# A change to a kernel

A Trainium2 kernel in Tile for eight cores. Each change is traced through the code before it is run; then its result is given, and at the end why.

## The reference

~~~python
import math
import jax, jax.numpy as jnp
from jax import lax
import numpy as np
D_MODEL = 1024
BATCH = 1
SEQ = 1024
DEPTH = 1
DEC_BATCH = 1
DEC_SEQ = 1024
PAST_LEN = 128
MIX_W = D_MODEL
POOL_W = MIX_W // 2
N_POOL = 4
POOL_GROUP = POOL_W // N_POOL
POOL_WINDOWS = (2, 4, 8, 16)
HEAD_DIM = 64
N_HEADS = (MIX_W - POOL_W) // HEAD_DIM
N_KV = 2
GROUP = N_HEADS // N_KV
Q_W = N_HEADS * HEAD_DIM
KV_W = N_KV * HEAD_DIM
IN_W = POOL_W + Q_W + 2 * KV_W
AX_DIM = HEAD_DIM // 2
ROPE_THETA = 10000.0
GRID_W = 64
Q_BLOCK = 128
D_FF = ((8 * D_MODEL // 3 + 255) // 256) * 256
PLE_DIM = 256
EPS = 1e-6
kernel_name = "hybrid_pool_gqa_axial_encoder"
def rms_norm(x, g):
    xf = x.astype(jnp.float32)
    y = xf * lax.rsqrt(jnp.mean(xf * xf, axis=-1, keepdims=True) + EPS)
    return (y * g.astype(jnp.float32)).astype(x.dtype)
def axial_rope_tables(seq):
    rows = seq // GRID_W
    row = jnp.repeat(jnp.arange(rows, dtype=jnp.float32), GRID_W)
    col = jnp.tile(jnp.arange(GRID_W, dtype=jnp.float32), rows)
    inv = 1.0 / (ROPE_THETA ** (jnp.arange(0, AX_DIM, 2, dtype=jnp.float32) / AX_DIM))
    ang = jnp.concatenate([row[:, None] * inv, col[:, None] * inv], axis=-1)
    return jnp.cos(ang), jnp.sin(ang)
def apply_rope(x, cos, sin):
    xf = x.astype(jnp.float32).reshape(*x.shape[:-1], HEAD_DIM // 2, 2)
    x0, x1 = xf[..., 0], xf[..., 1]
    c = cos[None, :, None, :]
    s = sin[None, :, None, :]
    out = jnp.stack([x0 * c - x1 * s, x0 * s + x1 * c], axis=-1)
    return out.reshape(x.shape).astype(x.dtype)
def pool_mixer(u, pool_w, pool_scale):
    B, S, _ = u.shape
    uf = u.astype(jnp.float32).reshape(B, S, N_POOL, POOL_GROUP)
    cs = jnp.concatenate([jnp.zeros((B, 1, N_POOL, POOL_GROUP), jnp.float32),
                          jnp.cumsum(uf, axis=1)], axis=1)
    t = jnp.arange(S)
    outs = []
    for g, w in enumerate(POOL_WINDOWS):
        lo = jnp.clip(t - w // 2, 0, S - 1)
        hi = jnp.clip(t + (w - 1 - w // 2), 0, S - 1)
        win = cs[:, hi + 1, g] - cs[:, lo, g]
        cnt = (hi - lo + 1).astype(jnp.float32)[None, :, None]
        outs.append(win / cnt - uf[:, :, g])
    m = jnp.stack(outs, axis=2).astype(u.dtype)
    y = jnp.einsum('bsgc,gcd->bsgd', m, pool_w)
    return y.reshape(B, S, POOL_W) * pool_scale
def block_attention(q, k, v):
    B, S, _, _ = q.shape
    nblk = S // Q_BLOCK
    scale = 1.0 / math.sqrt(HEAD_DIM)
    qb = q.reshape(B, nblk, Q_BLOCK, N_KV, GROUP, HEAD_DIM).transpose(1, 0, 2, 3, 4, 5)
    def one_block(qblk):
        s = jnp.einsum('bqkgd,bskd->bkgqs', qblk, k, preferred_element_type=jnp.float32) * scale
        p = jax.nn.softmax(s, axis=-1).astype(v.dtype)
        return jnp.einsum('bkgqs,bskd->bqkgd', p, v)
    o = lax.map(one_block, qb)
    return o.transpose(1, 0, 2, 3, 4, 5).reshape(B, S, Q_W)
def encoder_layer(x, p, ln_mix_pre, ln_mix_post, w_in, pool_w, pool_scale, q_norm, k_norm, w_out,
                  ln_ffn_pre, ln_ffn_post, w_gate, w_up, w_down, w_ple_proj, w_ple_gate, b_ple_gate):
    B, S, _ = x.shape
    cos, sin = axial_rope_tables(S)
    h = rms_norm(x, ln_mix_pre)
    z = h @ w_in
    u = z[..., :POOL_W]
    q = z[..., POOL_W:POOL_W + Q_W].reshape(B, S, N_HEADS, HEAD_DIM)
    k = z[..., POOL_W + Q_W:POOL_W + Q_W + KV_W].reshape(B, S, N_KV, HEAD_DIM)
    v = z[..., POOL_W + Q_W + KV_W:].reshape(B, S, N_KV, HEAD_DIM)
    pool_out = pool_mixer(u, pool_w, pool_scale)
    q = apply_rope(rms_norm(q, q_norm), cos, sin)
    k = apply_rope(rms_norm(k, k_norm), cos, sin)
    attn_out = block_attention(q, k, v)
    mix = jnp.concatenate([pool_out, attn_out], axis=-1) @ w_out
    x = x + rms_norm(mix, ln_mix_post)
    h = rms_norm(x, ln_ffn_pre)
    f = (jax.nn.silu(h @ w_gate) * (h @ w_up)) @ w_down
    x = x + rms_norm(f, ln_ffn_post)
    e = p @ w_ple_proj
    g = jax.nn.sigmoid((x @ w_ple_gate + b_ple_gate).astype(jnp.float32)).astype(x.dtype)
    return x + e * g
def setup_float32(seed: int = 0) -> dict:
    key = jax.random.key(0)
    ks = jax.random.split(key, 24)
    f32 = jnp.float32
    def nrm(k, shape, scale):
        return jax.random.normal(k, shape, f32) * scale
    def gain(k, shape):
        return 1.0 + 0.05 * jax.random.normal(k, shape, f32)
    return {
        "x_prompt": nrm(ks[0], (BATCH, SEQ, D_MODEL), 1.0),
        "x_sample": nrm(ks[1], (DEC_BATCH, DEC_SEQ, D_MODEL), 1.0),
        "p_prompt": nrm(ks[2], (DEPTH, BATCH, SEQ, PLE_DIM), 1.0),
        "p_sample": nrm(ks[3], (DEPTH, DEC_BATCH, DEC_SEQ, PLE_DIM), 1.0),
        "ln_mix_pre": gain(ks[4], (DEPTH, D_MODEL)),
        "ln_mix_post": gain(ks[5], (DEPTH, D_MODEL)),
        "w_in": nrm(ks[6], (DEPTH, D_MODEL, IN_W), D_MODEL ** -0.5),
        "pool_w": nrm(ks[7], (DEPTH, N_POOL, POOL_GROUP, POOL_GROUP), POOL_GROUP ** -0.5),
        "pool_scale": gain(ks[8], (DEPTH, POOL_W)),
        "q_norm": gain(ks[9], (DEPTH, HEAD_DIM)),
        "k_norm": gain(ks[10], (DEPTH, HEAD_DIM)),
        "w_out": nrm(ks[11], (DEPTH, MIX_W, D_MODEL), MIX_W ** -0.5),
        "ln_ffn_pre": gain(ks[12], (DEPTH, D_MODEL)),
        "ln_ffn_post": gain(ks[13], (DEPTH, D_MODEL)),
        "w_gate": nrm(ks[14], (DEPTH, D_MODEL, D_FF), D_MODEL ** -0.5),
        "w_up": nrm(ks[15], (DEPTH, D_MODEL, D_FF), D_MODEL ** -0.5),
        "w_down": nrm(ks[16], (DEPTH, D_FF, D_MODEL), D_FF ** -0.5),
        "w_ple_proj": nrm(ks[17], (DEPTH, PLE_DIM, D_MODEL), PLE_DIM ** -0.5),
        "w_ple_gate": nrm(ks[18], (DEPTH, D_MODEL, D_MODEL), D_MODEL ** -0.5),
        "b_ple_gate": nrm(ks[19], (DEPTH, D_MODEL), 0.02),
    }
def reference_float32(x_prompt, x_sample, p_prompt, p_sample, ln_mix_pre, ln_mix_post, w_in, pool_w, pool_scale,
              q_norm, k_norm, w_out, ln_ffn_pre, ln_ffn_post, w_gate, w_up, w_down,
              w_ple_proj, w_ple_gate, b_ple_gate):
    def trunk(x, p):
        for i in range(DEPTH):
            x = encoder_layer(x, p[i], ln_mix_pre[i], ln_mix_post[i], w_in[i], pool_w[i], pool_scale[i],
                              q_norm[i], k_norm[i], w_out[i], ln_ffn_pre[i], ln_ffn_post[i],
                              w_gate[i], w_up[i], w_down[i], w_ple_proj[i], w_ple_gate[i], b_ple_gate[i])
        return x
    y_prompt = trunk(x_prompt, p_prompt)
    y_sample = trunk(x_sample, p_sample)
    return (y_prompt, y_sample)
_drawn_inputs = setup_float32
def setup_float32(seed=0):
    import zlib
    import numpy as np
    out = dict(_drawn_inputs(seed))
    spreads = {}
    factors = {'q_norm': 8.0, 'k_norm': 8.0, 'b_ple_gate': 29.053}
    for name, (base, spread) in spreads.items():
        noise = np.random.default_rng([zlib.crc32(name.encode()), seed]).standard_normal(out[name].shape)
        drawn = base * np.exp(spread * noise) if base else spread * noise
        out[name] = __import__('jax').numpy.asarray(drawn.astype(out[name].dtype))
    for name, factor in factors.items():
        out[name] = (out[name] * factor).astype(out[name].dtype)
    return out
def setup_inputs():
    return {k: jnp.asarray(v).astype(jnp.bfloat16) for k, v in setup_float32(0).items()}
def reference(**inputs):
    out = reference_float32(**{k: v.astype(jnp.float32) for k, v in inputs.items()})
    return jax.tree.map(lambda v: v.astype(jnp.bfloat16), out)
~~~

## The kernel

This version passes the check below. Parts that the changes do not touch are left out, as marked.

~~~python
import contextlib
import types
import numpy as np
import concourse.bass as bass
import concourse.tile as tile
from concourse import mybir
from concourse.libnrt import PhysicalAddress, get_dma_mask_from_physical, logical_to_physical_core_id
from concourse.libnrt import TRN2_NUM_CORES_PER_NODE as NODE
BF = mybir.dt.bfloat16
F16 = mybir.dt.float16
F32 = mybir.dt.float32
ALU = mybir.AluOpType
ACT = mybir.ActivationFunctionType
AX = mybir.AxisListType
_SHARD = ("core_a", "core_b", "hbm")
EPS = 1e-6
WINDOWS = (2, 4, 8, 16)
MSCALE = 256.0
def input_shard_spec():
    return {
        "p_prompt": (None, None, _SHARD, None),
        "p_sample": (None, None, _SHARD, None),
    }
def _tables():
# ... lines 25 to 46 left out
    return rope, cnt.reshape(8, 512), mask.reshape(8, 32, 1)
def _route(logical, node_id_4):
    phys = [logical_to_physical_core_id(lg, node_id_4, trn_type="TRN2") for lg in (logical, logical - logical % 8)]
    return phys[1], get_dma_mask_from_physical(*phys)
def routes(arm):
    lg, node = arm.logical % NODE, arm.node_id_4
    first = lg - lg % 8
    total = sum(bin(_route(first + r, node)[1]).count("1") for r in range(1, 8))
    return (*_route(lg, node), total)
SAME_ARMS = [_route(lg, 0) for lg in range(NODE)] == [_route(lg, 1) for lg in range(NODE)]
def kernel(tc, ins, outs):
# ... lines 58 to 63 left out
    id16_d = nc.inline_tensor(np.eye(128, dtype=np.float16), name="ident_tab")
    xs = [ins["x_prompt"], ins["x_sample"]]
    ps = [ins["p_prompt"], ins["p_sample"]]
    w_in, w_out = ins["w_in"][0], ins["w_out"][0]
    w_gate, w_up, w_down = ins["w_gate"][0], ins["w_up"][0], ins["w_down"][0]
    w_pg, w_pp = ins["w_ple_gate"][0], ins["w_ple_proj"][0]
    ET = mybir.EngineType
    pid = nc.partition_id()
    with contextlib.ExitStack() as stack, (
        tc.sbuf_pool(name="wr", bufs=8)) as wr, (
        tc.sbuf_pool(name="cst", bufs=1)) as cst, (
        tc.sbuf_pool(name="act", bufs=1)) as act, (
        tc.sbuf_pool(name="tmp", bufs=2)) as tmp, (
        tc.psum_pool(name="ps", bufs=1)) as ps_pool, (
        tc.manual_schedule(engines={ET.PE, ET.SP, ET.Activation, ET.DVE, ET.Pool})):
        ph1 = stack.enter_context(contextlib.ExitStack())
        p1 = ph1.enter_context(tc.sbuf_pool(name="p1", bufs=1))
        def pbank(shape, dt=F32, tag="st", bufs=3):
            return ps_pool.tile(shape, dt, name="ps_" + tag, tag=tag, bufs=bufs)
        phS = stack.enter_context(contextlib.ExitStack())
        psS = phS.enter_context(tc.psum_pool(name="psS", bufs=1))
        def pbig(shape, dt=F32):
            return psS.tile(shape, dt, name="ps_s", tag="s", bufs=2)
        warm = cst.tile([128, 512], BF, name="warm")
        nc.vector.memset(warm[:], 0.0)
        wps = pbig([128, 2, 512])
        for i in range(9):
            nc.tensor.matmul(wps[:, 0, :], lhsT=warm[:, 0:128], rhs=warm[:], start=True, stop=True)
        nc.scalar.preload_act_table(ACT.Exp)
        x_sb = act.tile([128, 2, 1024], BF, name="x_sb")
        for t in range(2):
            nc.sync.dma_start(out=x_sb[:, t, :], in_=xs[t][0, bass.ds(pid * 128, 128), :])
        id16 = cst.tile([128, 128], F16, name="id16")
        nc.scalar.dma_start(out=id16[:], in_=id16_d[:, :])
        g8 = cst.tile([8, 2, 128], BF, name="g8")
        nc.scalar.dma_start(out=g8[:, 0, :], in_=ins["ln_mix_pre"][0].rearrange("(a b) -> a b", a=8))
        qkn = cst.tile([128, 2, 64], BF, name="qkn")
        nc.scalar.dma_start(out=qkn[:, 0, :], in_=ins["k_norm"][0].partition_broadcast(128))
        rope = cst.tile([128, 128], F32, name="rope")
        nc.scalar.dma_start(out=rope[:], in_=rope_d[bass.ds(pid * 128, 128), :])
        xh_sb = tmp.tile([128, 1024], BF, name="xh_sb", tag="h", bufs=2)[0:32, :]
        why = "pid is in range(8)"
        left = nc.s_assert_within((pid > 0) * (pid * 128 - 8), 0, 1016, skip_runtime_bounds_check_because=why)
        right = nc.s_assert_within((pid < 7) * (pid * 128 + 128), 0, 1016, skip_runtime_bounds_check_because=why)
        for t in range(2):
            nc.gpsimd.dma_start(out=xh_sb[t * 16:t * 16 + 8, :], in_=xs[t][0, bass.ds(left, 8), :])
            nc.gpsimd.dma_start(out=xh_sb[t * 16 + 8:t * 16 + 16, :], in_=xs[t][0, bass.ds(right, 8), :])
        hmask = cst.tile([32, 1], F32, name="hmask")
        nc.gpsimd.dma_start(out=hmask[:], in_=mask_d[bass.ds(pid * 32, 32), :])
        def wtile(src, ncols, pool=None, bufs=None):
            pool = pool or wr
            t_ = pool.tile([128, 4096], BF, name="wr", tag="wr")
            v = t_[:, 0:src.shape[1] * ncols].rearrange("p (a n) -> p a n", n=ncols)
            d = nc.sync.dma_start(out=v, in_=src)
            return v, d
        w_in_r = w_in.rearrange("(ko p) n -> p ko n", p=128)
        wkv, _ = wtile(w_in_r[:, :, 1024:1280], 256)
        kaug = p1.tile([65, 8, 2, 2, 128], F16, name="kaug")
        icnt = p1.tile([128, 4, 128], F16, name="icnt")
        nc.sync.dma_start(out=qkn[:, 1, :], in_=ins["q_norm"][0].partition_broadcast(128))
        wq = wr.tile([128, 4096], BF, name="wr", tag="wr").rearrange("p (a n) -> p a n", n=512)
        for hf in range(2):
            nc.sync.dma_start(out=wq[:, 4 * hf:4 * hf + 4, :], in_=w_in_r[:, 4 * hf:4 * hf + 4, 512:1024])
        nc.sync.dma_start(out=kaug[64:65].rearrange("o r g t k -> o (r g t k)"), in_=ones_d[:, :])
        nc.sync.dma_start(out=icnt[:].rearrange("p a b -> p (a b)"), in_=cnt_d[bass.ds(pid, 1), :].flatten().partition_broadcast(128))
        p_sb = p1.tile([128, 2, 256], BF, name="p_sb")
        for t in range(2):
            nc.sync.dma_start(out=p_sb[:, t, :], in_=ps[t][0, 0])
        wu, _ = wtile(w_in_r[:, :, 0:512], 512)
        nc.sync.dma_start(out=g8[:, 1, :], in_=ins["ln_ffn_pre"][0].rearrange("(a b) -> a b", a=8))
        ones = cst.tile([128, 128], F16, name="ones")
        nc.vector.memset(ones[:], 1.0)
        onesb = cst.tile([1, 128], BF, name="onesb")
        nc.vector.memset(onesb[:], 1.0)
        mhalf = cst.tile([128, 8], F32, name="mhalf")
        nc.vector.memset(mhalf[:], -0.5)
        vaug = p1.tile([128, 8, 2, 2, 65], BF, name="vaug")
        mine_v = p1.tile([128, 2, 2, 65], BF, name="mine_v")
        nc.vector.memset(mine_v[:, :, :, 64:65], 1.0)
        idb = cst.tile([128, 128], BF, name="idb")
        nc.vector.tensor_copy(idb[:], id16[:])
        def vtile():
            return tmp.tile([128, 16], F32, name="var", tag="var", bufs=4)
        def sstile():
            return tmp.tile([128, 2], F32, name="ss", tag="ss", bufs=6)
        def square(src, acc, parts=128):
            junk = tmp.tile([128, 1024], BF, name="junk", tag="junk", bufs=1)[0:parts, 0:src.free_size()]
            nc.scalar.activation(junk, src, ACT.Square, accum_out=acc)
        def power(v, parts=128, n=1):
            r = tmp.tile([128, 8], F32, name="rstd", tag="rstd", bufs=6)[0:parts, 0:n]
            nc.gpsimd.tensor_tensor(out=r, in0=v, in1=mhalf[0:parts, 0:n], op=ALU.pow)
            return r
        def mean_eps(ss, eps):
            v = vtile()
            nc.vector.tensor_scalar(out=v[:, 0:1], in0=ss[:, 0:1], scalar1=1.0 / 1024, scalar2=eps, op0=ALU.mult, op1=ALU.add)
            nc.vector.scalar_tensor_tensor(out=v[:, 1:2], in0=ss[:, 1:2], scalar=1.0 / 1024, in1=v[:, 0:1], op0=ALU.mult, op1=ALU.add)
            return v[:, 1:2]
        hT = p1.tile([128, 8, 2, 144], F16, name="hT")
        gT = cst.tile([128, 2, 8], F32, name="gT")
        def gain_T(i):
            pg8 = pbank([128, 8], BF)
            nc.tensor.transpose(pg8[:], g8[:, i, :], idb[0:8, 0:8])
            nc.vector.tensor_copy(gT[:, i, :], pg8[:])
        def x_T(t):
            pt = [pbank([128, 4, 128], BF) for _ in range(2)]
            for k in range(8):
                nc.tensor.transpose(pt[k // 4][:, k % 4, :], x_sb[:, t, k * 128:(k + 1) * 128], idb[:])
            for hf in range(2):
                ks = slice(hf * 4, hf * 4 + 4)
                if t and hf:
                    for k in range(4, 8):
                        nc.scalar.activation(hT[:, k, t, 8:136], pt[1][:, k - 4, :], ACT.Copy, scale=gT[:, 0, k:k + 1])
                else:
                    nc.vector.tensor_tensor(out=hT[:, ks, t, 8:136], in0=pt[hf][:], in1=gT[:, 0, ks].unsqueeze(2).to_broadcast([128, 4, 128]), op=ALU.mult)
        gain_T(0)
        ssx = sstile()
# ... lines 180 to 183 left out
        epsx = cst.tile([128, 2], F32, name="epsx")
        vx = vtile()[:, 0:2]
        nc.vector.tensor_scalar(out=vx, in0=ssx[:], scalar1=1.0 / 1024, scalar2=EPS, op0=ALU.mult, op1=ALU.add)
        nc.vector.tensor_scalar(out=epsx[:], in0=vx, scalar1=EPS, scalar2=None, op0=ALU.mult)
        rx = power(vx, n=2)
        def table(i, sc):
            C = cst.tile([128, 64], F32, name=f"C{i}")
            S = cst.tile([128, 64], F32, name=f"S{i}")
            gn = qkn[:, i, :]
            nc.vector.scalar_tensor_tensor(out=C[:], in0=gn, scalar=sc, in1=rope[:, 0:64], op0=ALU.mult, op1=ALU.mult)
            gp = gn.rearrange("p (i two) -> p i two", two=2)
            Sv = S[:].rearrange("p (i two) -> p i two", two=2)
            rv = rope[:, 64:128].rearrange("p (i two) -> p i two", two=2)
            for a in range(2):
                nc.vector.scalar_tensor_tensor(out=Sv[:, :, a], in0=gp[:, :, 1 - a], scalar=sc, in1=rv[:, :, a], op0=ALU.mult, op1=ALU.mult)
            return C, S
        def rope_square(src, na, nb):
            n = na * nb
            sq = tmp.tile([128, 512], F32, name="sq", tag="t2k", bufs=5)
            nc.scalar.activation(sq[:, 0:n * 64].rearrange("p (a b d) -> p a b d", a=na, d=64), src, ACT.Square)
            return sq
        def rope_norm(src, sq, na, nb, tab, eps_ap, out, eng):
            C, S = tab
# ... lines 207 to 209 left out
            V = nc.vector
            def v4(t_):
                return t_[:, 0:n * 64].rearrange("p (a b d) -> p a b d", a=na, d=64)
            def h4(ap, a):
                return ap.rearrange("p a b (i two) -> p a b i two", two=2)[:, :, :, :, a]
            ss = tmp.tile([128, 16], F32, name="ssh", tag="ssh", bufs=3)
            t1 = tmp.tile([128, 512], F32, name="t1", tag="t2k", bufs=5)
            t2 = tmp.tile([128, 512], F32, name="t2", tag="t2k", bufs=5)
            def bc(ap, shape):
                return ap.unsqueeze(1).unsqueeze(1).to_broadcast(shape)
# ... lines 220 to 232 left out
        mine_k = p1.tile([128, 2, 128], F16, name="mine_k")
        mine_ka = p1.tile([64, 2, 2, 128], F16, name="mine_ka")
        every = p1.tile([128, 8, 2, 128], F16, name="every")
# ... lines 236 to 239 left out
        kro = tmp.tile([128, 2, 2, 64], F16, name="kro", tag="kro", bufs=1)
# ... lines 241 to 245 left out
        qT = p1.tile([128, 2, 4, 128], F16, name="qT")
        qaug = p1.tile([65, 2, 2, 2, 2, 128], F16, name="qaug")
        pqs = [None, None]
        def q_proj(t, k0, k1):
            if k0 == 0:
                pqs[t] = pbig([128, 2, 512])
            for k in range(k0, k1):
                nc.tensor.matmul(pqs[t][:, 0, :], lhsT=hT[:, k, t, 8:136], rhs=wq[:, k, :], start=(k == 0), stop=(k == 7))
        def q_view(t):
            return pqs[t][:, 0, :].rearrange("p (a h d) -> p a h d", a=1, d=64)
        def q_norm(t, sq, eng):
            qro = tmp.tile([128, 4, 2, 64], F16, name="qro", tag="qro", bufs=2)
            rope_norm(q_view(t), sq, 1, 8, tab_q, epsx[:, t:t + 1], qro[:].rearrange("p j g d -> p g j d"), eng)
            return qro
        def rope_norm_pool(src, sq):
            G = nc.gpsimd
            C, S = tab_q
            S2 = S[:].rearrange("p (i two) -> p i two", two=2)
            qro = tmp.tile([128, 4, 2, 64], F16, name="qro", tag="qro", bufs=2)
            t1 = tmp.tile([128, 512], F32, name="t1", tag="t2k", bufs=5)
            t2 = tmp.tile([128, 512], F32, name="t2", tag="t2k", bufs=5)
            def v3(t_):
                return t_[:].rearrange("p (h d) -> p h d", d=64)
            def h3(t_, a):
                return t_[:].rearrange("p (h i two) -> p h i two", two=2, i=32)[:, :, :, a]
# ... lines 271 to 274 left out
            ss = tmp.tile([128, 16], F32, name="ssh", tag="ssh", bufs=3)
# ... lines 276 to 282 left out
        def q_transpose(t, qro):
            pqt = pbank([128, 4, 128], F16)
            for j in range(4):
                nc.tensor.transpose(pqt[:, j, :], qro[:, j, :, :].rearrange("p g d -> p (g d)"), id16[:])
            nc.scalar.copy(qT[:, t, :, :], pqt[:])
        def q_aug(t, eng):
            for g in range(2):
                eng(qaug[0:64, t, :, g, :, :], qT[g * 64:(g + 1) * 64, t, :, :].rearrange("p (h j) k -> p h j k", h=2))
# ... lines 291 to 295 left out
        qsq0 = rope_square(q_view(0), 1, 8)
        ph = pbank([128, 8, 32], BF)
        for k in range(8):
            nc.tensor.transpose(ph[:, k, :], xh_sb[:, k * 128:(k + 1) * 128], idb[0:32, 0:32])
        phv = ph[:].rearrange("p k (t s e) -> p k t s e", t=2, s=2)
        for t in range(2):
            for s in range(2):
                nc.vector.tensor_tensor(out=hT[:, :, t, s * 136:s * 136 + 8], in0=phv[:, :, t, s, :], in1=gT[:, 0, :].unsqueeze(2).to_broadcast([128, 8, 8]), op=ALU.mult)
        pk = pbank([128, 2, 128], F16)
        for t in range(2):
            nc.tensor.transpose(pk[:, t, :], kro[:, t, :, :].rearrange("p g d -> p (g d)"), id16[:])
        pka = pbank([128, 2, 2, 128], F16)
        for g in range(2):
            for t in range(2):
                nc.tensor.transpose(pka[0:64, g, t, :], kro[:, t, g, :], id16[:])
        nc.vector.tensor_copy(mine_k[:], pk[:])
        nc.scalar.copy(mine_ka[:], pka[0:64])
        vh = vtile()[0:32, 0:1]
        nc.vector.tensor_scalar(out=vh, in0=ssh, scalar1=1.0 / 1024, scalar2=EPS, op0=ALU.mult, op1=ALU.add)
        ue = p1.tile([128, 4, 288], F32, name="ue")
        rb = p1.tile([128, 2, 144], F32, name="rb")
        GB = [list(range(8))]
        with tc.collective(replica_groups=GB, shared_outs=[every[:], kaug[0:64], vaug[:]], sems=3) as cc:
            inc = cc.remote_dma_broadcast_einops(every[:].rearrange("p r t k -> p r (t k)"), mine_k[:].rearrange("p t k -> p (t k)"), remote_sem=cc.sems[0], repeat="R p f -> S p R f")
            inc = cc.remote_dma_broadcast_einops(kaug[0:64].rearrange("p r g t k -> p r (g t k)"), mine_ka[:].rearrange("p g t k -> p (g t k)"), remote_sem=cc.sems[1], repeat="R p f -> S p R f")
            inc = cc.remote_dma_broadcast_einops(vaug[:].rearrange("p r t g d -> p r (t g d)"), mine_v[:].rearrange("p t g d -> p (t g d)"), remote_sem=cc.sems[2], repeat="R p f -> S p R f")
            trigger = cc.last_trigger
            q_proj(1, 0, 8)
            q0 = q_norm(0, qsq0, nc.vector)
            rh = power(vh, 32)
            qs1 = tmp.tile([128, 512], F32, name="qs1", tag="t2k", bufs=5)
            nc.scalar.copy(qs1[:], pqs[1][:, 0, :])
            qsq1 = rope_square(q_view(1), 1, 8)
            q1 = rope_norm_pool(qs1, qsq1)
            rhm = tmp.tile([32, 1], F32, name="rhm", tag="rhm", bufs=1)
            dg = p1.tile([128, 3, 128], F16, name="dg")
            pT = act.tile([128, 2, 2, 128], BF, name="pT")
            ppt = pbank([128, 2, 2, 128], BF)
            for t in range(2):
                for k in range(2):
                    nc.tensor.transpose(ppt[:, t, k, :], p_sb[:, t, k * 128:(k + 1) * 128], idb[:])
            nc.scalar.copy(pT[:], ppt[:])
            def u_proj(g):
                pu = pbank([128, 288])
                for k in range(8):
                    nc.tensor.matmul(pu[:], lhsT=wu[:, k, g * 128:(g + 1) * 128], rhs=hT[:, k, :, :].rearrange("p t e -> p (t e)"), start=(k == 0), stop=(k == 7))
                    if k == 3:
                        yield
                nc.scalar.copy(ue[:, g, :], pu[:])
                yield
            def u_scale(g):
                nc.gpsimd.tensor_tensor(out=ue[:, g, :], in0=ue[:, g, :], in1=rb[:].rearrange("p t e -> p (t e)"), op=ALU.mult)
            fl0 = u_proj(0)
            next(fl0)
            next(fl0)
            fl1 = u_proj(1)
            next(fl1)
            q_transpose(0, q0)
            cc.wait_inc(cc.sems[0], inc, acquire=[every[:]])
            cc.wait_inc(cc.sems[1], inc, acquire=[kaug[0:64]])
            cc.wait_inc(cc.sems[2], inc, acquire=[vaug[:]])
        poolw = p1.tile([128, 4, 128], BF, name="poolw")
        first = nc.sync.dma_start(out=poolw[:], in_=ins["pool_w"][0].rearrange("g c d -> c g d"))
        tc.add_manual_dep(first.ins, trigger.ins.name, mybir.DependencyInfo(mybir.DependencyClass.Sync, mybir.DependencyReason.DATA), reason="the exchange goes first")
        pscale = p1.tile([128, 512], BF, name="pscale")
        nc.sync.dma_start(out=pscale[:], in_=ins["pool_scale"][0].partition_broadcast(128))
        w_out_r = w_out.rearrange("(ko p) n -> p ko n", p=128)
        wo = [wtile(w_out_r[:, 4 * i:4 * i + 4, :], 1024)[0] for i in range(2)]
        gains = {}
        wpp = act.tile([128, 2, 1024], BF, name="wpp")
        nc.sync.dma_start(out=wpp[:], in_=w_pp.rearrange("(ko p) n -> p ko n", p=128))
        gains["ln_mix_post"] = cst.tile([128, 1024], BF, name="ln_mix_post")
        nc.sync.dma_start(out=gains["ln_mix_post"][:], in_=ins["ln_mix_post"][0].partition_broadcast(128))
        bple = cst.tile([1, 1024], BF, name="bple")
        nc.sync.dma_start(out=bple[:], in_=ins["b_ple_gate"][0:1, :])
        wg_r = w_gate.rearrange("(ko p) n -> p ko n", p=128)
        wu_r = w_up.rearrange("(ko p) n -> p ko n", p=128)
        wgt, wut = [], []
        def load_gu(i, pg=None, pu=None):
            n = min(512, 2816 - 512 * i)
            wgt.append(wtile(wg_r[:, :, 512 * i:512 * i + n], n, pg)[0])
            wut.append(wtile(wu_r[:, :, 512 * i:512 * i + n], n, pu)[0])
        for i in range(3):
            load_gu(i)
        mixT = act.tile([128, 8, 2, 128], BF, name="mixT")
        mT = p1.tile([128, 4, 2, 128], BF, name="mT")
        def mixer():
            uev = ue[:].rearrange("p g (t e) -> p g t e", t=2)
            nc.gpsimd.tensor_tensor(out=poolw[:], in0=poolw[:], in1=pscale[:].rearrange("p (g d) -> p g d", g=4), op=ALU.mult)
            prev = uev
            for g in range(4):
                w = WINDOWS[g]
                sh = max(1, w // 4)
                lo, hi = w // 2, 144 - (w // 2 - 1)
                a = p1.tile([128, 4, 2, 144], F32, name="a", tag="a", bufs=2)
                src = prev if g == 0 else prev[:, 1:5 - g]
                if g == 0:
                    i0, i1 = src[:, :, :, lo - 1:hi - 1], src[:, :, :, lo:hi]
                else:
                    i0, i1 = src[:, :, :, lo - sh:hi - sh], src[:, :, :, lo + sh:hi + sh]
                for t in range(2):
                    nc.gpsimd.tensor_tensor(out=a[:, 0:4 - g, t, lo:hi], in0=i0[:, :, t], in1=i1[:, :, t], op=ALU.add)
                md = tmp.tile([128, 2, 128], F32, name="md", tag="md", bufs=2)
                nc.gpsimd.tensor_tensor(out=md[:], in0=a[:, 0, :, 8:136], in1=icnt[:, g:g + 1, :].to_broadcast([128, 2, 128]), op=ALU.mult)
                nc.gpsimd.tensor_tensor(out=mT[:, g, :, :], in0=md[:], in1=uev[:, g, :, 8:136], op=ALU.subtract)
                prev = a
                if g == 0:
                    q_aug(1, nc.gpsimd.tensor_copy)
        poolws = poolw
        def pool_out(g):
            py = pbank([128, 2, 128])
            nc.tensor.matmul(py[:], lhsT=poolws[:, g, :], rhs=mT[:, g, :, :], start=True, stop=True)
            nc.vector.tensor_copy(mixT[:, g, :, :], py[:])
        e_sb = act.tile([128, 1024], BF, name="e_sb")
        def e_proj(t, hf, pe):
            for k in range(2):
                nc.tensor.matmul(pe[:], lhsT=pT[:, t, k, :], rhs=wpp[:, k, hf * 512:(hf + 1) * 512], start=(k == 0), stop=(k == 1))
        def e_first(hf):
            pe = pbank([128, 512])
            e_proj(0, hf, pe)
            nc.scalar.copy(e_sb[:, hf * 512:(hf + 1) * 512], pe[:])
        pmaxs = [tmp.tile([128, 2, 2, 2], F32, name=f"pmax{n}", tag="pmax", bufs=4) for n in range(4)]
        def s_unit(n, j2, c):
            t, h = n // 2, n % 2
            sp = pbig([128, 2, 512])
            for g in range(2):
                nc.tensor.matmul(sp[:, g, :], lhsT=qT[g * 64:(g + 1) * 64, t, 2 * h + j2, :],
                                 rhs=every[g * 64:(g + 1) * 64, 4 * c:4 * c + 4, t, :], start=True, stop=True)
            nc.vector.tensor_reduce(out=pmaxs[n][:, c, :, j2], in_=sp[:], axis=AX.X, op=ALU.max)
        negms = [None] * 4
        def neg_max(n):
            mx = tmp.tile([128, 4], F32, name="mx", tag="mx", bufs=2)
            nc.vector.tensor_tensor(out=mx[:].rearrange("p (g j) -> p g j", g=2), in0=pmaxs[n][:, 0], in1=pmaxs[n][:, 1], op=ALU.max)
            negms[n] = tmp.tile([128, 4], F16, name="negm", tag="negm", bufs=2)
            nc.vector.tensor_scalar(out=negms[n][:], in0=mx[:], scalar1=-1.0 / MSCALE, scalar2=None, op0=ALU.mult)
        def m_row(n):
            t, h = n // 2, n % 2
            pm = pbank([128, 512])
            for i in range(4):
                nc.tensor.matmul(pm[64:65, i * 128:(i + 1) * 128], lhsT=negms[n][:, i:i + 1], rhs=id16[:], start=True, stop=True)
            nc.scalar.copy(qaug[64:65, t, h].rearrange("p g j k -> p (g j k)"), pm[64:65, :])
        attns = [tmp.tile([128, 2, 4, 64], BF, name=f"attn{t}", tag="attn", bufs=2) for t in range(2)]
        LAG = 3
        def attn_steps(n):
            t, h = n // 2, n % 2
            po = pbank([128, 4, 65], tag="o", bufs=1)
            pend = []
            def pv(kb, PT):
                for i in range(4):
                    nc.tensor.matmul(po[:, i, :], lhsT=PT[:, i, :], rhs=vaug[:, kb, t, i // 2, :], start=(kb == 0 and i == 0), stop=(kb == 7 and i == 3), skip_group_check=True)
            for kb in range(8):
# ... lines 447 to 449 left out
                PT = p1.tile([128, 4, 128], BF, name="PT", tag="PT", bufs=6)
# ... lines 451 to 457 left out
            rs = tmp.tile([128, 4], F32, name="rs", tag="rs", bufs=2)
# ... lines 459 to 461 left out
        def attn_T(n):
            t, h = n // 2, n % 2
            pa = pbank([128, 2, 128], BF)
            for g in range(2):
                nc.tensor.transpose(pa[:, g, :], attns[t][:, g, 2 * h:2 * h + 2, :].rearrange("p j d -> p (j d)"), idb[:])
            for g in range(2):
                (nc.scalar.copy if n in (0, 3) else nc.vector.tensor_copy)(mixT[:, 4 + 2 * g + h, t, :], pa[:, g, :])
        def chain():
            for n in range(4):
                yield from attn_steps(n)
# ... lines 472 to 486 left out
        def fills():
            yield from fl1
            for g in range(2, 4):
                yield from u_proj(g)
            q_transpose(1, q1)
            yield
# ... lines 493 to 521 left out
        def pwide(dt=F32):
            return [psW.tile([128, 512], dt, name="ps_w", tag="w") for _ in range(2)]
        x1 = act.tile([128, 2, 1024], F32, name="x1")
        h2T = act.tile([128, 8, 2, 128], F16, name="h2T")
        KO = ((4, 6, 5, 7, 0, 1, 2, 3), (0, 1, 2, 3, 4, 6, 5, 7))
        def half_stats(src, st, hf, gain, eps):
            square(src[:], st.ss[:, hf:hf + 1])
            if hf:
                st.r = power(mean_eps(st.ss, eps))
            nc.vector.tensor_tensor(out=st.sg[:, hf * 512:hf * 512 + 512], in0=src[:], in1=gain[:, hf * 512:hf * 512 + 512], op=ALU.mult)
        def post_norm(st, base, out):
            for hf in range(2):
                sl = slice(hf * 512, hf * 512 + 512)
                nc.vector.scalar_tensor_tensor(out=out[:, sl], in0=st.sg[:, sl], scalar=st.r, in1=base[:, sl], op0=ALU.mult, op1=ALU.add)
        def stats():
            return types.SimpleNamespace(ss=sstile(), sg=tmp.tile([128, 1024], F32, name="sgn", tag="n", bufs=1), pm=pwide())
# ... lines 538 to 553 left out
        def mid_norm(t):
# ... lines 555 to 562 left out
            hs[t] = tmp.tile([128, 1024], F16, name="h", tag="h", bufs=2)
# ... lines 564 to 567 left out
        def h2_T(t):
            pt = [pbank([128, 4, 128], F16) for _ in range(2)]
            for k in range(8):
                nc.tensor.transpose(pt[k // 4][:, k % 4, :], hs[t][:, k * 128:(k + 1) * 128], id16[:])
            nc.vector.tensor_tensor(out=h2T[:, 0:4, t, :], in0=pt[0][:], in1=gT[:, 1, 0:4].unsqueeze(2).to_broadcast([128, 4, 128]), op=ALU.mult)
            for k in range(4, 8):
                nc.scalar.activation(h2T[:, k, t, :], pt[1][:, k - 4, :], ACT.Copy, scale=gT[:, 1, k:k + 1])
        aT = act.tile([128, 22, 2, 128], BF, name="aT")
        def ffn(b, t0, nt):
            pg = psW.tile([128, 2, 256], F32, name="ps_w", tag="w") if b % 2 else pbank([128, 2, 256])
            i, o = b // 4, (b % 4) * 128
            n = nt * 128
            for a, w in enumerate((wgt, wut)):
                for k in range(8):
                    nc.tensor.matmul(pg[:, a, 0:n], lhsT=w[i][:, k, o:o + 128], rhs=h2T[:, k, t0:t0 + nt, :].rearrange("p t e -> p (t e)"), start=(k == 0), stop=(k == 7))
            th = tmp.tile([128, 256], F32, name="th", tag="th", bufs=3)
            nc.scalar.activation(th[:, 0:n], pg[:, 0, 0:n], ACT.Tanh, scale=0.5)
            sg = tmp.tile([128, 256], F32, name="sg", tag="sg", bufs=3)
            nc.vector.scalar_tensor_tensor(out=sg[:, 0:n], in0=th[:, 0:n], scalar=1.0, in1=pg[:, 0, 0:n], op0=ALU.add, op1=ALU.mult)
            nc.vector.tensor_tensor(out=aT[:, b, t0:t0 + nt, :].rearrange("p t e -> p (t e)"), in0=pg[:, 1, 0:n], in1=sg[:, 0:n], op=ALU.mult)
        def steps(it, n):
            for _ in range(n):
                next(it, None)
        w0, w1 = w_out_steps(0, False), w_out_steps(1, True)
        m0, m1 = mid_norm(0), mid_norm(1)
        for i in range(8):
            next(at)
            if i == 1:
                m_row(3)
            for g in ((0,), (1,), (2, 3))[i] if i < 3 else ():
                pool_out(g)
            if i == 6:
                attn_T(2)
            steps(w0, 2)
        for i in range(3):
            next(at)
            steps(w1, 1)
        next(at)
        next(m0)
        steps(w1, 3)
        for _ in at:
            pass
        next(m0)
        steps(w1, 3)
        attn_T(3)
        next(m0)
        next(m0)
        steps(w1, 3)
        e_first(0)
# ... lines 617 to 619 left out
        for b in range(early):
# ... lines 621 to 623 left out
            if b < 4:
                next(m1)
            if b == 5:
                e_first(1)
# ... lines 628 to 639 left out
        gains["ln_ffn_post"] = p2.tile([128, 1024], BF, name="ln_ffn_post")
        nc.sync.dma_start(out=gains["ln_ffn_post"][:], in_=ins["ln_ffn_post"][0].partition_broadcast(128))
        wpg_r = w_pg.rearrange("(ko p) n -> p ko n", p=128)
        wpg = [wtile(wpg_r[:, 4 * i:4 * i + 4, :], 1024)[0] for i in range(2)]
        for b in range(b0):
            ffn(b, 1, 1)
        for b in range(b0, 22):
            ffn(b, 0, 2)
        x2 = p2.tile([128, 2, 1024], F32, name="x2")
        x2T = p2.tile([128, 8, 2, 128], BF, name="x2T")
        gath = [wgt[3], wut[3], wgt[4], wut[4]]
        xbs = [None, None]
        def down_half(t, hf, pd, at=None, then=None):
            for k in range(22):
                if k == at:
                    then()
                nc.tensor.matmul(pd[hf][:], lhsT=aT[:, k, t, :], rhs=wd[k // 4][:, k % 4, hf * 512:(hf + 1) * 512], start=(k == 0), stop=(k == 21))
        def down_norm(t, st):
            post_norm(st, x1[:, t, :], x2[:, t, :])
            xbs[t] = tmp.tile([128, 1024], BF, name="xb", tag="h", bufs=2)
            for hf in range(2):
                nc.scalar.copy(xbs[t][:, hf * 512:hf * 512 + 512], x2[:, t, hf * 512:hf * 512 + 512])
        def x2_T(t):
            pt = [pbank([128, 4, 128], BF) for _ in range(2)]
            for k in range(8):
                nc.tensor.transpose(pt[k // 4][:, k % 4, :], xbs[t][:, k * 128:(k + 1) * 128], idb[:])
            for hf in range(2):
                (nc.scalar.copy if hf else nc.vector.tensor_copy)(x2T[:, hf * 4:hf * 4 + 4, t, :], pt[hf][:])
        pieces = [(0, 0, 512), (0, 512, 512)] + [(1, 0, 256), (1, 256, 256), (1, 512, 256), (1, 768, 128), (1, 896, 128)]
        gv = [gath[t * 2 + c // 512][:, :, c % 512:c % 512 + n] for t, c, n in pieces]
        def ple_mm(t, c, n):
            sl = slice(c, c + n)
            pgt = pbank([128, 512])[:, 0:n]
            nc.tensor.matmul(pgt, lhsT=onesb[:], rhs=bple[:, sl], start=True, stop=False)
            for k in range(8):
                nc.tensor.matmul(pgt, lhsT=x2T[:, k, t, :], rhs=wpg[k // 4][:, k % 4, sl], start=False, stop=(k == 7))
            return pgt
        ys = [None] * len(pieces)
        def ple_gate(i, pgt):
            t, c, n = pieces[i]
            sl = slice(c, c + n)
            sg = tmp.tile([128, 512], F32, name="sgm", tag="t2k", bufs=5)[:, 0:n]
            nc.scalar.activation(sg, pgt, ACT.Tanh, scale=0.5)
            yield
            m = tmp.tile([128, 512], F32, name="eg", tag="t2k", bufs=5)[:, 0:n]
            e = e1[c // 512][:, c % 512:c % 512 + n] if t else e_sb[:, sl]
            nc.vector.scalar_tensor_tensor(out=m, in0=sg, scalar=1.0, in1=e, op0=ALU.add, op1=ALU.mult)
            yield
            ys[i] = tmp.tile([128, 512], BF, name="y", tag="y", bufs=5)[:, 0:n]
            nc.vector.scalar_tensor_tensor(out=ys[i], in0=m, scalar=0.5, in1=x2[:, t, sl], op0=ALU.mult, op1=ALU.add)
        def send(cc, i):
            t, c, n = pieces[i]
            for arm in tc.SwitchCoreId([ET.Pool, ET.SP], n=NODE if SAME_ARMS else 2 * NODE):
                dst, mine, total = routes(arm)
                pa = PhysicalAddress.from_phys(dst)
                if arm.logical % 8:
                    cc.remote_dma(gv[i][:, arm.logical % 8, :], ys[i], remote_sem=cc.sems[i], pid=pa.pnc, routing_id=pa.rid, dma_engine_mask=mine)
                else:
                    if i == 0:
                        cc.wait_entry_barrier(synchronizes=[gt[:] for gt in gath])
                    cc.wait_inc(cc.sems[i], total, acquire=[gv[i][:, 1:8, :]])
                    nc.sync.dma_start(out=outs[t][0, 0:128, c:c + n], in_=ys[i])
                    nc.sync.dma_start(out=outs[t][0, 128:1024, c:c + n].rearrange("(r p) f -> p r f", p=128), in_=gv[i][:, 1:8, :])
        def half(t, hf, st, at=None, then=None):
            down_half(t, hf, st.pm, at, then)
            half_stats(st.pm[hf], st, hf, gains["ln_ffn_post"], 4 * EPS)
        st = stats()
        half(0, 0, st)
        half(0, 1, st)
        down_norm(0, st)
        with tc.collective(replica_groups=GB, shared_outs=[gt[:] for gt in gath], sems=len(pieces)) as cc:
            st = stats()
            half(1, 0, st, 17, lambda: x2_T(0))
            for _ in ple_gate(0, ple_mm(*pieces[0])):
                pass
            send(cc, 0)
            half(1, 1, st)
            g1 = ple_gate(1, ple_mm(*pieces[1]))
            next(g1)
            e1 = pwide()
            for hf in range(2):
                e_proj(1, hf, e1[hf])
            down_norm(1, st)
            next(g1)
            x2_T(1)
            for _ in g1:
                pass
            send(cc, 1)
            for i in range(2, len(pieces)):
                for _ in ple_gate(i, ple_mm(*pieces[i])):
                    pass
                send(cc, i)
        stack.close()
~~~

## The check

Each version is built for the chip and then run in the instruction-level simulator with its race detector on. The run must end, and the outputs must be finite and agree with the reference within bounds. A version can fail by a data race, a semaphore race, a deadlock, NaN or inf, wrong values, a read of memory that it has not written, or a refusal by the build. The simulator fills memory that was never written with NaN and refuses most reads of bytes that still belong to an earlier tile. Tile gives a tile its slot at its first write; tiles of one tag take their slots in the order in which the code first writes them, while other ready work may be reordered; a deadlock over slots is found when the kernel is built. The race detector takes semaphore waits and drains, with what follows from them, as order. Queue order serves between TensorE's matmuls and transposes, except in the row-tile case below; on another engine it does not order a compute instruction's write after an earlier compute instruction's read, whatever the distance. It also counts as data races, when nothing orders them, two engines on one PSUM bank and 32-partition quadrant, reads included; two matmuls from different row tiles of one tiling mode into one bank and quadrant; and two Pool instructions in which different Q7 cores both read or both write the same 16 partitions, the cores being counted from each operand's start partition. A wait on an engine's compute instruction covers its earlier compute instructions. Most reads of SBUF or PSUM bytes last written under another tensor's name are refused, padding included.

## Change 1, to the kernel above

~~~diff
--- before.py
+++ after.py
@@ -133,8 +133,6 @@
         nc.sync.dma_start(out=g8[:, 1, :], in_=ins["ln_ffn_pre"][0].rearrange("(a b) -> a b", a=8))
         ones = cst.tile([128, 128], F16, name="ones")
         nc.vector.memset(ones[:], 1.0)
-        onesb = cst.tile([1, 128], BF, name="onesb")
-        nc.vector.memset(onesb[:], 1.0)
         mhalf = cst.tile([128, 8], F32, name="mhalf")
         nc.vector.memset(mhalf[:], -0.5)
         vaug = p1.tile([128, 8, 2, 2, 65], BF, name="vaug")
@@ -366,8 +364,8 @@
         nc.sync.dma_start(out=wpp[:], in_=w_pp.rearrange("(ko p) n -> p ko n", p=128))
         gains["ln_mix_post"] = cst.tile([128, 1024], BF, name="ln_mix_post")
         nc.sync.dma_start(out=gains["ln_mix_post"][:], in_=ins["ln_mix_post"][0].partition_broadcast(128))
-        bple = cst.tile([1, 1024], BF, name="bple")
-        nc.sync.dma_start(out=bple[:], in_=ins["b_ple_gate"][0:1, :])
+        bple = cst.tile([128, 1024], BF, name="bple")
+        nc.sync.dma_start(out=bple[:], in_=ins["b_ple_gate"][0].partition_broadcast(128))
         wg_r = w_gate.rearrange("(ko p) n -> p ko n", p=128)
         wu_r = w_up.rearrange("(ko p) n -> p ko n", p=128)
         wgt, wut = [], []
@@ -655,24 +653,31 @@
                     then()
                 nc.tensor.matmul(pd[hf][:], lhsT=aT[:, k, t, :], rhs=wd[k // 4][:, k % 4, hf * 512:(hf + 1) * 512], start=(k == 0), stop=(k == 21))
         def down_norm(t, st):
-            post_norm(st, x1[:, t, :], x2[:, t, :])
             xbs[t] = tmp.tile([128, 1024], BF, name="xb", tag="h", bufs=2)
-            for hf in range(2):
-                nc.scalar.copy(xbs[t][:, hf * 512:hf * 512 + 512], x2[:, t, hf * 512:hf * 512 + 512])
-        def x2_T(t):
-            pt = [pbank([128, 4, 128], BF) for _ in range(2)]
+            for a, b in ((0, 256), (256, 512), (512, 1024)):
+                nc.vector.scalar_tensor_tensor(out=xbs[t][:, a:b], in0=st.sg[:, a:b], scalar=st.r, in1=x1[:, t, a:b], op0=ALU.mult, op1=ALU.add)
+            for a in range(0, 1024, 512):
+                sl = slice(a, a + 512)
+                nc.gpsimd.tensor_scalar(out=x2[:, t, sl], in0=st.sg[:, sl], scalar1=st.r, scalar2=None, op0=ALU.mult)
+                nc.gpsimd.tensor_tensor(out=x2[:, t, sl], in0=x2[:, t, sl], in1=x1[:, t, sl], op=ALU.add)
+        def x2_T(t, pt):
             for k in range(8):
                 nc.tensor.transpose(pt[k // 4][:, k % 4, :], xbs[t][:, k * 128:(k + 1) * 128], idb[:])
             for hf in range(2):
                 (nc.scalar.copy if hf else nc.vector.tensor_copy)(x2T[:, hf * 4:hf * 4 + 4, t, :], pt[hf][:])
-        pieces = [(0, 0, 512), (0, 512, 512)] + [(1, 0, 256), (1, 256, 256), (1, 512, 256), (1, 768, 128), (1, 896, 128)]
+        def t_banks():
+            return [pbank([128, 4, 128], BF) for _ in range(2)]
+        pieces = [(0, 0, 512), (0, 512, 256), (0, 768, 256)] + [(1, 256 * i, 256) for i in range(4)]
         gv = [gath[t * 2 + c // 512][:, :, c % 512:c % 512 + n] for t, c, n in pieces]
-        def ple_mm(t, c, n):
-            sl = slice(c, c + n)
-            pgt = pbank([128, 512])[:, 0:n]
-            nc.tensor.matmul(pgt, lhsT=onesb[:], rhs=bple[:, sl], start=True, stop=False)
+        def ple_bias(i, tag="st", bufs=3):
+            t, c, n = pieces[i]
+            pgt = pbank([128, 512], tag=tag, bufs=bufs)[:, 0:n]
+            nc.scalar.copy(pgt, bple[:, c:c + n])
+            return pgt
+        def ple_mm(i, pgt):
+            t, c, n = pieces[i]
             for k in range(8):
-                nc.tensor.matmul(pgt, lhsT=x2T[:, k, t, :], rhs=wpg[k // 4][:, k % 4, sl], start=False, stop=(k == 7))
+                nc.tensor.matmul(pgt, lhsT=x2T[:, k, t, :], rhs=wpg[k // 4][:, k % 4, c:c + n], start=False, stop=(k == 7), skip_group_check=True)
             return pgt
         ys = [None] * len(pieces)
         def ple_gate(i, pgt):
@@ -685,21 +690,27 @@
             e = e1[c // 512][:, c % 512:c % 512 + n] if t else e_sb[:, sl]
             nc.vector.scalar_tensor_tensor(out=m, in0=sg, scalar=1.0, in1=e, op0=ALU.add, op1=ALU.mult)
             yield
-            ys[i] = tmp.tile([128, 512], BF, name="y", tag="y", bufs=5)[:, 0:n]
+            ys[i] = tmp.tile([128, n], BF, name="y", tag=f"y{n}", bufs=6 if n == 256 else 1)[:]
             nc.vector.scalar_tensor_tensor(out=ys[i], in0=m, scalar=0.5, in1=x2[:, t, sl], op0=ALU.mult, op1=ALU.add)
+        NP, OWN_LEAD = len(pieces), 2
         def send(cc, i):
-            t, c, n = pieces[i]
             for arm in tc.SwitchCoreId([ET.Pool, ET.SP], n=NODE if SAME_ARMS else 2 * NODE):
                 dst, mine, total = routes(arm)
                 pa = PhysicalAddress.from_phys(dst)
-                if arm.logical % 8:
-                    cc.remote_dma(gv[i][:, arm.logical % 8, :], ys[i], remote_sem=cc.sems[i], pid=pa.pnc, routing_id=pa.rid, dma_engine_mask=mine)
+                r = arm.logical % 8
+                if r:
+                    cc.remote_dma(gv[i][:, r, :], ys[i], remote_sem=cc.sems[i], local_sem=cc.sems[NP], pid=pa.pnc, routing_id=pa.rid, dma_engine_mask=mine)
+                    if i == NP - 1:
+                        cc.wait_inc(cc.sems[NP], NP * bin(mine).count("1"), acquire_for_writing=ys, block_collective=True)
                 else:
                     if i == 0:
                         cc.wait_entry_barrier(synchronizes=[gt[:] for gt in gath])
-                    cc.wait_inc(cc.sems[i], total, acquire=[gv[i][:, 1:8, :]])
+                    t, c, n = pieces[i]
                     nc.sync.dma_start(out=outs[t][0, 0:128, c:c + n], in_=ys[i])
-                    nc.sync.dma_start(out=outs[t][0, 128:1024, c:c + n].rearrange("(r p) f -> p r f", p=128), in_=gv[i][:, 1:8, :])
+                    for j in range(max(0, i - OWN_LEAD), NP if i == NP - 1 else i - OWN_LEAD + 1):
+                        t, c, n = pieces[j]
+                        cc.wait_inc(cc.sems[j], total, acquire=[gv[j][:, 1:8, :]])
+                        nc.sync.dma_start(out=outs[t][0, 128:1024, c:c + n].rearrange("(r p) f -> p r f", p=128), in_=gv[j][:, 1:8, :])
         def half(t, hf, st, at=None, then=None):
             down_half(t, hf, st.pm, at, then)
             half_stats(st.pm[hf], st, hf, gains["ln_ffn_post"], 4 * EPS)
@@ -707,26 +718,40 @@
         half(0, 0, st)
         half(0, 1, st)
         down_norm(0, st)
-        with tc.collective(replica_groups=GB, shared_outs=[gt[:] for gt in gath], sems=len(pieces)) as cc:
+        with tc.collective(replica_groups=GB, shared_outs=[gt[:] for gt in gath], sems=NP + 1) as cc:
             st = stats()
-            half(1, 0, st, 17, lambda: x2_T(0))
-            for _ in ple_gate(0, ple_mm(*pieces[0])):
-                pass
-            send(cc, 0)
+            pt = t_banks()
+            p0 = ple_bias(0)
+            half(1, 0, st, 17, lambda: x2_T(0, pt))
+            p1_ = ple_bias(1, "o", 1)
+            for i, pgt in ((0, p0), (1, p1_)):
+                for _ in ple_gate(i, ple_mm(i, pgt)):
+                    pass
+                send(cc, i)
+            p2_ = ple_bias(2)
             half(1, 1, st)
-            g1 = ple_gate(1, ple_mm(*pieces[1]))
-            next(g1)
+            p3_ = ple_bias(3, "o", 1)
+            g2 = ple_gate(2, ple_mm(2, p2_))
+            next(g2)
             e1 = pwide()
             for hf in range(2):
                 e_proj(1, hf, e1[hf])
             down_norm(1, st)
-            next(g1)
-            x2_T(1)
-            for _ in g1:
+            next(g2)
+            pt = t_banks()
+            p4_ = ple_bias(4)
+            x2_T(1, pt)
+            for _ in g2:
                 pass
-            send(cc, 1)
-            for i in range(2, len(pieces)):
-                for _ in ple_gate(i, ple_mm(*pieces[i])):
+            send(cc, 2)
+            pn = p3_
+            nxt = p4_
+            for i in range(3, NP):
+                ple_mm(i, pn)
+                g = ple_gate(i, pn)
+                next(g)
+                pn, nxt = nxt, (ple_bias(i + 2) if i + 2 < NP else None)
+                for _ in g:
                     pass
                 send(cc, i)
         stack.close()
~~~

### Trace

1. The diff, in order.
- `onesb` is removed from `cst`.
- `bple` becomes [128, 1024] BF, loaded by `partition_broadcast(128)`.
- `down_norm`: VectorE writes `xbs[t]` in three spans straight from `st.sg` and `x1`. Pool writes `x2[:, t]` in two halves by `tensor_scalar` and `tensor_tensor`. The ScalarE copies go.
- `x2_T` takes its banks as an argument, and `t_banks()` allocates them (tag "st").
- `pieces` stays at seven, now of 512, 256, 256 and four of 256 columns.
- `ple_bias` writes the bias into PSUM by `nc.scalar.copy` (tag "st", or "o" with one buffer). `ple_mm` loses its `onesb` matmul and has `start=False` on all eight matmuls, with `skip_group_check=True`.
- `ys` get tags y512 (1 slot) and y256 (6 slots).
- `send` gains `local_sem=cc.sems[NP]`, a final wait on it, and a lag of `OWN_LEAD = 2` in the receiving arm.
- The tail is rescheduled around these, with `sems=NP + 1`.

2. Does anything still read `onesb`, or a row of `bple` that is not written? The only reader of `onesb` was the removed matmul. `bple` has 128 rows, all filled by one DMA, and ScalarE reads `bple[:, c:c + n]` over those rows. Both close there.

3. Space. A [1, 1024] tile already reserved 2048 bytes on every partition, so `bple` costs nothing more. The y tags go from 5 × 1024 = 5120 to 1024 + 6 × 512 = 4096 bytes. The new tail is no larger.

4. `down_norm` operands. VectorE writes bf16 `xbs` from fp32 SBUF operands. Pool reads `st.sg`, `st.r` and `x1`, all declared in SBUF, as `st.r` comes from `power`; no Pool operand is in PSUM. Do the two Pool instructions clash between cores? All tiles start at partition 0, so core k meets its own 16 partitions in both. `x2` is complete for a span before `ple_gate` reads it, through Tile's dependency on the tile. `st.sg` (tag "n", one slot) is reused by the second `stats()`, whose write must wait for VectorE and Pool; both readers precede it in code. No fault shows.

5. `send`, by hand. For i = 0, `range(0, -1)` is empty; i = 1 gives `range(0, 0)`, empty; i = 2 gives j = 0; i = 3, 4, 5 give j = 1, 2, 3; i = 6 gives `range(4, 7)`, so 4, 5, 6. All seven pieces are stored once, each after `cc.wait_inc(cc.sems[j], total, ...)`. The local semaphore has seven DMAs in total, and the wait asks `NP * bin(mine).count("1")`, the same per-DMA unit as `total` in `routes`. Six y256 pieces have six slots, so no slot is reused while a send reads it. This closes.

6. What remains is the seeded accumulation. The question is whether the bits let the first `start=False` matmul add to the ScalarE seed. The Trainium skill's PSUM page says that ScalarE and VectorE writes neither set nor clear `has_written`. A matmul without `first_mm` adds where the bit is set and overwrites where it is clear. So each `ple_bias` depends on the last TensorE write to its bank.

7. The "o" bank: pieces 1 and 3. Its last TensorE user is `po`, with `start=(kb == 0 and i == 0)`. One clear happens, then four outputs of 65 columns set bits on columns 0..259. Piece 1 has 256 columns, so all its bits are set and the bias is added. Piece 3 follows piece 1 in that bank and finds the same bits. These two are right.

8. The "st" bank of `p0`. Before the tail the last "st" users are `ffn` calls with even b: 16, 18 and 20. Whatever `b0` is, the two printed loops run b = 0..21, and nothing printed after them takes an "st" slot before `p0` and the first `t_banks`. By first write, the `p0` copy precedes the transposes of `x2_T(0, pt)`, which run at k = 17 of `half(1, 0)`. So `p0` takes a slot that one of those `ffn` calls used last.

9. The bits an `ffn` leaves. Its loop is `for a, w in enumerate((wgt, wut))`, with `start=(k == 0)` for each a. For a = 0, columns 0..n−1 get bits. For a = 1, k = 0 has `start=True` into columns 256..256+n−1 of the same 2 KiB bank, and clears the bits of the whole bank, as the same page states: the zero region is the bank on the written quadrants, whichever bytes are written. That harms nothing in `ffn`, because group a = 0 is complete. Afterwards columns 0..255 are clear, and only columns from 256 are set.

10. Trip i = 0: `nc.scalar.copy(pgt, bple[:, 0:512])` fills 512 columns. Then `ple_mm(0, p0)`, k = 0, `start=False`: columns 0..255 have clear bits, so the product overwrites the seed and sets the bits; k = 1..7 add. Columns 256..511 are set if n was 256 and keep their bias. So the output columns 0..255 of `y_prompt` rows are gated without bias.

11. Do later pieces escape? If slots go A = `p0`, B and C = `pt`, then the eight matmuls set all 512 columns of A, and a piece whose seed took A next would be right. `p4_` is first written before `x2_T(1, pt)` and can take a slot that bf16 transposes used. Such a transpose clears the bank's bits as `first_mm` does, and on the skill's measurement sets none of its own, so piece 4 would lose its bias as well. `ple_bias(5)` likely meets the same. Which slot each gets depends on the releases, so only `p0` is firm.

12. Slots for `ple_bias(5)`: at i = 3 it is written while `p4_` is still held. One of the two `pt` banks of `x2_T(1)` is free once its copy has run, and those copies precede it. No cycle follows from taking a free slot.

13. Size of the error. `b_ple_gate` is 0.02 × 29.053, a spread of about 0.58. Dropping it shifts the gate by up to a quarter of that per unit, about 0.1 or more in `g`, multiplied by `e` of order one. All 1024 rows of at least 256 columns are hit. The values stay finite, since both seed and product are finite.

14. Weighing. Copies, semaphores, slots and Pool operands close. The lost seed in `p0` follows on every schedule, from `ffn`'s second `start=True`; pieces on transposed banks add to it. No hazard is raised, since Tile orders ScalarE and TensorE on the bank. The forecast is finite but wrong gate values, found by the comparison with the reference.

Verdict before the run: it gives wrong values (chance of passing: 13 in 100).

### Result

The version gave wrong values.

~~~text
AssertionError: relative error 4.748152e-02 > 2e-2
assert 0.04748152204465675 < 0.02
~~~

## Trying a fix

Steps 9 to 11 already found it. The message's relative error 4.748152e-02 exceeds its bound 2e-2; this fits finite gates lacking bias where `ple_mm` overwrites the seed. Every `ple_bias` needs a seed through TensorE with `start=True`, since ScalarE cannot set the bits.

~~~diff
--- before.py
+++ after.py
@@ -673,10 +673,10 @@
             t, c, n = pieces[i]
             pgt = pbank([128, 512], tag=tag, bufs=bufs)[:, 0:n]
-            nc.scalar.copy(pgt, bple[:, c:c + n])
+            nc.tensor.matmul(pgt, lhsT=idb[:], rhs=bple[:, c:c + n], start=True, stop=False)
             return pgt
         def ple_mm(i, pgt):
             t, c, n = pieces[i]
             for k in range(8):
-                nc.tensor.matmul(pgt, lhsT=x2T[:, k, t, :], rhs=wpg[k // 4][:, k % 4, c:c + n], start=False, stop=(k == 7), skip_group_check=True)
+                nc.tensor.matmul(pgt, lhsT=x2T[:, k, t, :], rhs=wpg[k // 4][:, k % 4, c:c + n], start=False, stop=(k == 7))
             return pgt
         ys = [None] * len(pieces)
~~~

The identity matmul writes each row of `bple` unchanged and sets the bits of all n columns, so eight products add in every piece, whatever used the bank before. At most three "st" tiles are live, as before, and no tile is added. Groups now stay open across `half` and the transposes, but in separate banks. The restored group check in the "o" bank after `po`, or a race hidden by the wrong values, is the remaining risk. Chance of passing: 85 in 100.

The patched version passed the check.

The run confirms the seed through TensorE: the patched version passed, though it was not run on a chip. It cures the fault and keeps the early bias. It gives up the ScalarE seed for one matmul per piece. No run tested the removal of `skip_group_check=True` alone. "Every `ple_bias` needs a seed through TensorE" is too strong: by step 7, pieces 1 and 3 found their bits set. The code shows no other place to mend.

## Why change 1 failed

The deciding rule is on the Trainium skill's PSUM page: ScalarE writes neither set nor clear `has_written`, and a matmul without `first_mm` overwrites where the bit is clear. Before the change, the `onesb` matmul with `start=True` wrote the bias through TensorE and set the bits of its columns.

A chip would be harmed too: the page reports this bit behaviour as measured on trn2.

The trace in hindsight. The trace's forecast was right. Step 6 decided it, and steps 9 and 10 followed it to a bank.

Step 13's "All 1024 rows of at least 256 columns are hit" follows from step 10, since each of the eight cores runs the same code on its own 128 rows; derived that way it rests on step 8, like step 10. Step 8's claim that "`p0` takes a slot that one of those `ffn` calls used last" assumes that the eleven even `ffn` calls passed through all three "st" slots, which is likely but which the printed code does not fix. Step 14's "on every schedule", said of `p0`, rests on it.

Step 11's "only `p0` is firm" is false, because piece 5 is firmer. `p4_` is first written before `x2_T(1, pt)` and is held until its own `ple_mm` and Tanh, so those bf16 transposes use the other two of the three "st" slots. `ple_bias(5)` is the next "st" tile and comes while `p4_` is still held, so it must take one of these two banks. The transposes left its bits clear, so piece 5 lost its bias whatever the releases. Step 7 assumes that no left-out line uses the "o" bank after `po`.

The failure and the repair together settle that some bias was lost. The runs alone do not show in which piece. The patched version keeps the changed `send`, `pieces` and `down_norm`, so the check bears out steps 4 and 5.

To carry over. When a change replaces the `start=True` matmul of an accumulation by a ScalarE or VectorE seed, check which TensorE instruction last wrote that bank and which `has_written` bits it left, including a later `start=True` elsewhere in the same bank.
